# A change to a kernel

A Trainium2 kernel in Tile. Each change is traced through the code before it is run; then its result is given, and at the end why.

## The inputs

From the reference program:

~~~python
D_MODEL = 1024
BATCH = 1
SEQ = 256
DEPTH = 2
CHUNK = 64
HEAD_DIM = 64
QBLOCK = 128
ROPE_THETA = 10000.0
EPS = 1e-6
NEG = -1e30
A_HEADS = 8
IDX_HEADS = 4
IDX_DIM = 64
IDX_TOPK_MAX = 256
B_HEADS = 8
B_PAST_CHUNKS = 8
B_REL_CLIP = 256
C_HEADS = 8
D_HEADS = 8
D_KV_HEADS = 2
D_GROUP = D_HEADS // D_KV_HEADS
D_WINDOW = 128
D_WINDOW_CHUNKS = -(-D_WINDOW // CHUNK)
D_FF = 2816
CONV_WIDTH = 3
N_EVEN = (DEPTH + 1) // 2
N_ODD = DEPTH // 2
EVEN_SPLITS = (A_HEADS * HEAD_DIM, A_HEADS * HEAD_DIM, A_HEADS * HEAD_DIM,
               IDX_HEADS * IDX_DIM, IDX_DIM, IDX_HEADS,
               B_HEADS * HEAD_DIM, B_HEADS * HEAD_DIM, B_HEADS * HEAD_DIM)
ODD_SPLITS = (C_HEADS * HEAD_DIM, C_HEADS * HEAD_DIM, C_HEADS * HEAD_DIM, C_HEADS,
              D_HEADS * HEAD_DIM, D_KV_HEADS * HEAD_DIM, D_KV_HEADS * HEAD_DIM)
EVEN_IN = sum(EVEN_SPLITS)
ODD_IN = sum(ODD_SPLITS)
EVEN_OUT = (A_HEADS + B_HEADS) * HEAD_DIM
DEPTH_2 = 1
CONV_CH = D_MODEL
CONV_K = 31
def setup_inputs(seed=0):
    out = dict(first_inputs(seed))
    for name, value in second_inputs(seed + 1).items():
        if name != "x":
            out[name + "_2"] = value
    return out
def setup_inputs(seed=0):
    import zlib
    import numpy as np
    out = dict(_drawn_inputs(seed))
    spreads = {}
    factors = {'sinks': 8.0,
     'conv_dw_b_2': 8.0,
     'conv_ln_g_2': 3.172,
     'conv_ln_b_2': 26.839,
     'delta_norm_g_2': 3.784,
     'g_pl_2': 23.722,
     'g_pl_proj_2': 9.739,
     'g_ffn_2': 2.715}
    for name, (base, spread) in spreads.items():
        noise = np.random.default_rng([zlib.crc32(name.encode()), seed]).standard_normal(out[name].shape)
        drawn = base * np.exp(spread * noise) if base else spread * noise
        out[name] = jnp.asarray(drawn.astype(out[name].dtype))
    for name, factor in factors.items():
        out[name] = (out[name] * factor).astype(out[name].dtype)
    return out
~~~

## The kernel

This version passes the check below. Parts that the changes do not touch are left out, as marked.

~~~python
from contextlib import ExitStack
import numpy as np
import concourse.bacc as _bacc
import concourse.bass as bass
import concourse.tile as tile
from concourse import mybir
from concourse._compat import with_exitstack
from concourse.bass_utils import run_bass_kernel_spmd
F32 = mybir.dt.float32
FR = mybir.dt.float32r
BF = mybir.dt.bfloat16
I32 = mybir.dt.int32
AF = mybir.ActivationFunctionType
OP = mybir.AluOpType
AX = mybir.AxisListType
PSUM = bass.MemoryType.PSUM
T = 256
D = 1024
DFF = 2816
NEG = -1e30
EPS = 1e-6
LN_EPS = 1e-5
SEQ = """g0 s e g1 k0 k1 h k2 k3 n p0 p1 v0 d0 p2 v1 d1 v2 p3 d2 g2 z0 z1 v3 d3 g3 z2 u0 u1 z3 u2 u3 v4 y0 v5 y1 y2 v6 y3 o
v7 l x0 x1 x2 x3""".split()
NATIVE = ("b0", "a0", "q0", "k0")
XF, XE, XO, XL = 1, 1, 1, 1
XR = 1
P_NAT, P_UP, P_DN, P_OUT, P_ODD = 2, 2, 2, 2, 2
def up_down(up, down):
    s = []
    for i in range(11):
        s += [(up, 0, 8, 256 * i, 256), (up, 0, 8, DFF + 256 * i, 256)]
    for i in range(4):
        s += [(down, k0, nk, 256 * i, 256) for k0, nk in ((0, 8), (8, 7), (15, 7))]
    return s
def weight_spec():
    w8 = lambda n, cols: [(n, 0, 8, c, 256) for c in cols]
    halves = lambda n, k0: [(n, k0, 4, 0, 512), (n, k0, 4, 512, 512)]
    s = [("even_in", 0, 8, 1792, 68)] + w8("even_in", (1536, 1860, 2116, 2372, 2628, 2884, 3140))
    s += w8("even_in", (0, 256, 512, 768, 1024, 1280))
    s += halves("even_out", 4) + halves("even_out", 0)
    s += up_down("up0", "down0")
    s += [("odd_in", 0, 8, 1536, 8)] + w8("odd_in", (1544, 1800, 2056)) + w8("odd_in", range(0, 1536, 256))
    s += halves("odd_out", 4) + halves("odd_out", 0)
    s += up_down("up1", "down1")
    first = {"g": (1024, 0), "k": (3072,), "p": (2048, 4096), "z": (5120,), "x": (6176,), "y": (7200,)}
    for q in SEQ:
        s += w8("in2", [c + 256 * int(q[1]) for c in first.get(q[0], ())])
        if q == "e":
            s += [("in2", 0, 8, 6144, 32)]
        if q == "o":
            s += w8("delta_out", range(0, 1024, 256))
    s += w8("conv_out", range(0, 1024, 256))
    s += w8("o", range(0, 1024, 256))
    u = up_down("up2", "down2")
    s += u[:2] + [("pl_proj", 0, 2, 0, 1024)] + u[2:]
    s += w8("pl_gate", range(0, 1024, 256))
    return s
def columns():
    off, o = {}, 0
    for n, w in (("g_mix0", 8), ("g_mix1", 8), ("g_ffn0", 8), ("g_ffn1", 8), ("g_out", 8), ("g_mix2", 8),
                 ("g_ffn2", 8), ("g_pl", 8), ("cw0", 132), ("cw1", 132), ("cb0", 44), ("cb1", 44),
                 ("dw", 248), ("dwb", 8), ("lng", 8), ("lnb", 8), ("qkvw", 120), ("dng", 1),
                 ("klg", 64), ("klb", 64), ("fb", 8), ("sink", 8), ("alog", 16), ("dtb", 16)):
        off[n] = (o, w)
        o += w
    return off, o
def constants():
    p = np.arange(128)
    c = {}
    c["ident"] = np.eye(128, dtype=np.float32)
    inv = np.float32(1.0) / (np.float32(10000.0) ** (np.arange(0, 64, 2, dtype=np.float32) / np.float32(64)))
    ang = np.arange(T, dtype=np.float32)[:, None] * inv[None, :].astype(np.float32)
    cos, sin = np.cos(ang).astype(np.float32), np.sin(ang).astype(np.float32)
    c["cos"] = np.concatenate([cos, cos], 1).reshape(2, 128, 64).transpose(1, 0, 2).reshape(128, 128)
    c["sin"] = np.concatenate([-sin, sin], 1).reshape(2, 128, 64).transpose(1, 0, 2).reshape(128, 128)
    blocks = ((0, 0), (1, 0), (1, 1))
    chunk = [np.where((k * 128 + p[None, :]) // 64 <= (q * 128 + p[:, None]) // 64, 0.0, NEG) for q, k in blocks]
    win = []
    for q, k in blocks:
        d = (q * 128 + p[:, None]) // 64 - (k * 128 + p[None, :]) // 64
        win.append(np.where((d >= 0) & (d <= 2), 0.0, NEG))
    c["mchunk"] = np.concatenate(chunk, 1)
    c["mwin"] = np.concatenate(win, 1)
    c["mcaus"] = np.where(p[None, :] <= p[:, None], 0.0, NEG)
    c["le"] = (p[:, None] <= p[None, :]) * 1.0
    c["ge"] = (p[:, None] >= p[None, :]) * 1.0
    c["lt"] = (p[:, None] < p[None, :]) * 1.0
    c["gt"] = (p[:, None] > p[None, :]) * 1.0
    c["mf"] = np.where(p[:, None] <= p[None, :], 0.0, NEG)
    c["mb"] = np.where(p[:, None] >= p[None, :], 0.0, NEG)
    lev = []
    a, b = p[:, None] % 64, p[None, :64]
    for e in range(6):
        w = 1 << e
        low = lambda r, c: (r // (2 * w) == c // (2 * w)) & (r // w % 2 == 1) & (c // w % 2 == 0)
        lev += [(a == b) * 1.0 - low(a, b), (a == b) * 1.0 - low(b, a)]
    c["lev"] = np.concatenate(lev, 1)
    return c
CONST_A = ("ident", "cos", "sin", "mcaus", "le", "ge", "lt", "gt", "mf", "mb")
NGAIN = 64
def const_layout():
    c = constants()
    off, o = {}, 0
    for n in CONST_A:
        off[n] = (o, c[n].shape[1])
        o += c[n].shape[1]
    return c, off, o
MMB = 3
WARM = 13
F16 = mybir.dt.float16
WSZ = 8 * 256
class Weights:
    def __init__(self, nc, flat, spec, raw, hi, lo):
        self.nc, self.flat, self.spec = nc, flat, spec
        self.rawp, self.hip, self.lop = raw, hi, lo
        self.i, self.off = 0, 0
        self.extra, self.nraw, self.turn, self.rturn = None, 0, 0, 0
        self.ready = []
    def more(self, pool, n, nraw=0):
        self.extra, self.nraw, self.turn, self.rturn = (pool, n), nraw, 0, 0
    def rings(self):
        if self.extra is None:
            return self.hip, self.lop, {}
        self.turn += 1
        p, n = self.extra
        if (self.turn - 1) % (n + 2) < 2:
            return self.hip, self.lop, {}
        return p, p, {"bufs": n}
    def raw(self, name, t=None):
        n, k0, nk, c0, w = self.spec[self.i]
        assert n == name, (n, name)
        p, kw = self.rawp, {}
        if self.extra is not None and self.nraw:
            self.rturn += 1
            if (self.rturn - 1) % (self.nraw + 2) >= 2:
                p, kw = self.extra[0], {"bufs": self.nraw}
        if t is None:
            t = p.tile([128, WSZ], F32, tag="raw", name=f"raw{self.i}", **kw)
        self.nc.sync.dma_start(t[:, :nk * w], bass.AP(tensor=self.flat.tensor, offset=self.flat.offset + self.off,
                                                      ap=[[nk * w, 128], [1, nk * w]]))
        self.i += 1
        self.off += 128 * nk * w
        return t[:, :nk * w].rearrange("p (k c) -> p k c", k=nk)
    def prepare(self, name, parts=1):
        self.ready.append(self.split(name, parts))
    def split(self, name, parts=1):
        if self.ready:
            return self.ready.pop(0)
        r = self.raw(name)
        nk, w = r.shape[1], r.shape[2]
        hp, lp, kw = self.rings()
        hi = hp.tile([128, WSZ], FR, tag="hi", name=f"hi{self.i}", **kw)[:, :nk * w]
        lo = lp.tile([128, WSZ], FR, tag="lo", name=f"lo{self.i}", **kw)[:, :nk * w]
        hi, lo = (t.rearrange("p (k c) -> p k c", k=nk) for t in (hi, lo))
        n = -(-nk // parts)
        for a in range(0, nk, n):
            b = min(nk, a + n)
            self.nc.scalar.copy(hi[:, a:b], r[:, a:b])
            self.nc.vector.tensor_tensor(lo[:, a:b], r[:, a:b], hi[:, a:b].bitcast(F32), OP.subtract)
        return hi, lo
@with_exitstack
def emit(ctx, tc, A):
    nc = tc.nc
    V, S, PE = nc.vector, nc.scalar, nc.tensor
    pool = lambda name, bufs, **k: ctx.enter_context(tc.tile_pool(name=name, bufs=bufs, **k))
    cp, sp = pool("cp", 1), pool("sp", 1)
    W = Weights(nc, A["wts"], weight_spec(), pool("raw", 2), pool("hi", 2), pool("lo", 2))
    banks = {}
    def phase(stack, name, tags):
        p = stack.enter_context(tc.tile_pool(name=name, bufs=1, space=PSUM))
        banks.clear()
        banks.update({t: (p, t, n) for t, n in tags.items()})
    def bank(tag, name):
        p, tag, n = banks[tag]
        return p.tile([128, 512], F32, tag=tag, name=name, bufs=n)
    poff, npar = columns()
    gain = cp.tile([128, NGAIN], F32, name="gain")
    nc.sync.dma_start(gain, A["gain"])
    h = cp.tile([128, 8, T], F32, name="h")
    for k in range(0, 8, 2):
        nc.sync.dma_start(h[:, k:k + 2], A["xT"][:, k:k + 2])
    hgp = pool("hgp", 1)
    hg = hgp.tile([128, 8, T], F32, tag="hg", name="hg")
    xp = pool("xp", 1)
    new_xs = lambda: xp.tile([128, 8, 512], FR, tag="xs0", name="xs0")
    xs1 = cp.tile([128, 8, 512], FR, name="xs1")
    acc = cp.tile([128, T], F32, name="acc")
    ones = cp.tile([128, 128], F32, name="ones")
    V.memset(ones, 1.0)
    onesm = cp.tile([128, 128], F32, name="onesm")
    V.memset(onesm, 1.0 / D)
    S.activation(acc[:, :1], ones[:, :1], AF.Square)
    _, coff, ncst = const_layout()
    cst = cp.tile([128, ncst], F32, name="cst")
    par = cp.tile([128, npar - NGAIN], F32, name="par")
    C = {n: cst[:, o:o + w] for n, (o, w) in coff.items()}
    Pm = {n: gain[:, o:o + w] if o < NGAIN else par[:, o - NGAIN:o - NGAIN + w] for n, (o, w) in poff.items()}
    ident = C["ident"]
    def mm(out, lhsT, rhs, start=True, stop=True):
        PE.matmul(out, lhsT=lhsT, rhs=rhs, start=start, stop=stop, skip_group_check=True)
    def transpose(out, in_):
        PE.transpose(out, in_, ident)
    def mmA(out, w, xs, m, k0=0, start=True, stop=True, ks=None):
        hi, lo = w
        ks = range(hi.shape[1]) if ks is None else ks
        for n, k in enumerate(ks):
            a, b = hi[:, k, 128 * m:128 * m + 128], lo[:, k, 128 * m:128 * m + 128]
            x = xs(k) if callable(xs) else xs[:, k0 + k]
            mm(out, a, x[:, :T], start and n == 0, False)
            mm(out, a, x[:, T:], False, False)
            mm(out, b, x[:, :T], False, stop and n == len(ks) - 1)
    def mmN(out, raw, x, m):
        n = raw.shape[1]
        for k in range(n):
            mm(out, raw[:, k, 128 * m:128 * m + 128], x[:, k], k == 0, k == n - 1)
    def mmB(out, w, xs, j, c0=0, cn=None):
        hi, lo = w
        nk, cn = hi.shape[1], cn or hi.shape[2]
        for k in range(nk):
            xh, xl = xs[:, k, 128 * j:128 * j + 128], xs[:, k, T + 128 * j:T + 128 * j + 128]
            mm(out, xh, hi[:, k, c0:c0 + cn], k == 0, False)
            mm(out, xh, lo[:, k, c0:c0 + cn], False, False)
            mm(out, xl, hi[:, k, c0:c0 + cn], False, k == nk - 1)
    def split_into(xs_k, src, scale=None):
        if scale is None:
            S.copy(xs_k[:, :T], src)
            V.tensor_tensor(xs_k[:, T:], src, xs_k[:, :T].bitcast(F32), OP.subtract)
        else:
            S.activation(xs_k[:, :T], src, AF.Copy, scale=scale)
            V.scalar_tensor_tensor(xs_k[:, T:], src, scale, xs_k[:, :T].bitcast(F32), OP.mult, OP.subtract)
    def small(n, name, bufs=2):
        return sp.tile([128, n], F32, tag=name, name=name, bufs=bufs)
    def rsqrt(out, m, n):
        t, mh = small(32, "nw_t")[:, :n], small(32, "nw_m")[:, :n]
        V.tensor_scalar(t.bitcast(I32), m.bitcast(I32), 1, None, OP.logical_shift_right)
        V.tensor_scalar(out.bitcast(I32), t.bitcast(I32), -1, 0x5F3759DF, OP.mult, OP.add)
        V.tensor_scalar(mh, m, -0.5, None, OP.mult)
        for _ in range(3):
            V.tensor_tensor(t, out, out, OP.mult)
            V.tensor_tensor(t, t, mh, OP.mult)
            V.scalar_tensor_tensor(out, t, 1.5, out, OP.add, OP.mult)
    def square_acc(k, src, dst, **scale):
        q = dst if k == 0 else sp.tile([128, T], F32, tag="sq", name="sq", bufs=2)
        S.activation(q, src, AF.Square, **scale)
        if k:
            V.tensor_tensor(dst, dst, q, OP.add)
    def mean_cols(a):
        ps = bank("t", "mc")
        for j in range(2):
            mm(ps[:, j:j + 1], a[:, 128 * j:128 * j + 128], onesm[:, 0:1])
        return ps[:, :2]
    def row_bcast(col, name):
        dg = sp.tile([128, T], F32, tag="diag", name="diag", bufs=1)
        for j in range(2):
            V.tensor_scalar(dg[:, 128 * j:128 * j + 128], ident, col[:, j:j + 1], None, OP.mult)
        ps = bank("t", name)
        mm(ps[:, :T], ones, dg)
        return ps[:, :T]
    def rstd_cols(a, eps=EPS):
        m, r = small(2, "rm"), small(2, "rs", 3)
        V.tensor_scalar(m, mean_cols(a), eps, None, OP.add)
        rsqrt(r, m, 2)
        return r
    def rstd_row(r):
        t = sp.tile([128, T], F32, tag="rsb", name="rsb", bufs=2)
        S.copy(t, row_bcast(r, "rb"))
        return t
    def residual(k, ps):
        V.tensor_tensor(h[:, k], h[:, k], ps, OP.add)
        square_acc(k, h[:, k], acc)
    def scaled_xs(rb, keep=False):
        for k in range(8):
            t = hg[:, k] if keep else sp.tile([128, T], F32, tag="xh", name="xh", bufs=2)
            V.tensor_tensor(t, hg[:, k], rb, OP.mult)
            split_into(xs1[:, k], t)
    def pieces_A(name, xs, n, use, parts=None):
        for i in range(n):
            w = W.split(name, parts or P_ODD)
            ps = bank("mm", "mmA")
            for m in range(2):
                mmA(ps[:, T * m:T * m + T], w, xs, m)
            for m in range(2):
                use(2 * i + m, ps[:, T * m:T * m + T])
    def ffn(up, dn, g, conv, beside=None):
        with ExitStack() as st:
            fp = st.enter_context(tc.tile_pool(name=up, bufs=1))
            if XF:
                W.more(fp, XF, XR if conv is not None else 0)
                st.callback(lambda: setattr(W, "extra", None))
            phase(st, up + "p", {"mm": 6, "t": 2})
            def scale(dst, ps):
                V.tensor_tensor(dst.rearrange("p (m t) -> p m t", m=2), ps.rearrange("p (m t) -> p m t", m=2),
                                rb[:, None, :].to_broadcast([128, 2, T]), OP.mult)
            for k in range(8):
                if conv is None:
                    split_into(xs1[:, k], h[:, k], g[:, k:k + 1])
                else:
                    S.activation(hg[:, k], h[:, k], AF.Copy, scale=g[:, k:k + 1])
            rb = rstd_row(rstd_cols(acc))
            hid = fp.tile([128, 22, 512], FR, tag="hid", name="hid")
            for i in range(11):
                src = []
                native = i == 0 and conv is not None
                for q in range(2):
                    ps = bank("mm", "mmU")
                    w = W.raw(up) if native else W.split(up, P_UP)
                    for m in range(2):
                        if native:
                            mmN(ps[:, T * m:T * m + T], w, hg, m)
                        else:
                            mmA(ps[:, T * m:T * m + T], w, xs1, m)
                    src.append(ps)
                if i == 0 and beside is not None:
                    beside()
                if native:
                    scaled_xs(rb)
                if native or conv is None:
                    for q in range(2):
                        t = fp.tile([128, 512], F32, tag=f"cv{q}" if conv is None else "sil", name="uns", bufs=2)
                        scale(t, src[q])
                        src[q] = t
                if conv is not None:
                    cw, cb = conv
                    for q in range(2):
                        a = fp.tile([128, 512], F32, tag=f"cv{q}", name="cv", bufs=2)
# ... lines 327 to 334 left out
                s = fp.tile([128, 512], F32, tag="sil", name="sil", bufs=2)
# ... lines 336 to 341 left out
            for i in range(4):
                ps = bank("mm", "mmD")
                k0 = 0
                for a in range(3):
                    w = W.split(dn, P_DN)
                    for m in range(2):
                        mmA(ps[:, T * m:T * m + T], w, hid, m, k0, a == 0 and m == 0, a == 2)
# ... lines 349 to 351 left out
    QB = ((0, 128), (128, 384))
    def attend(hd, qT, kT, v, logits, ap, y, sink):
# ... lines 354 to 356 left out
        L = logits(hd, ps)
        nm = small(2, "at_nm", 3)
        for j, (a, b) in enumerate(QB):
            V.tensor_reduce(nm[:, j:j + 1], L[:, a:b], AX.X, OP.max, negate=True)
        if sink is not None:
            V.tensor_scalar(nm, nm, sink[1][:, hd:hd + 1], None, OP.min)
        pr = ap.tile([128, 384], F32, tag="at_p", name="at_p", bufs=3)
        sm = small(2, "at_sm", 3)
        for j, (a, b) in enumerate(QB):
            S.activation(pr[:, a:b], L[:, a:b], AF.Exp, bias=nm[:, j:j + 1], accum_out=sm[:, j:j + 1])
        if sink is not None:
            es = small(2, "at_es", 3)
            S.activation(es, nm, AF.Exp, bias=sink[0][:, hd:hd + 1])
# ... lines 370 to 376 left out
        pT = ap.tile([128, 384], F32, tag="at_pT", name="at_pT", bufs=3)
        S.copy(pT, tp[:, :384])
        mm(y, v(0), pT[:, 0:256], True, False)
        mm(y[:, 128:256], v(1), pT[:, 256:384], False, True)
    def attention(qT, kT, vN, logits, ap, ys, k0, kv=lambda hd: hd, sink=None):
        for p in range(4):
            yp = bank("y", "at_y")
            for hd in (2 * p, 2 * p + 1):
                o, c = 64 * (hd % 2), kv(hd)
                attend(hd, qT[o:o + 64, p], kT(hd, o), lambda kb: vN[:, kb, 64 * c:64 * c + 64], logits, ap,
                       yp[o:o + 64, :T], sink)
            split_into(ys[:, k0 + p], yp[:, :T])
    def out_proj(name, ys, first):
        ac = [bank("mm", "mmO") for _ in range(4)]
        dst = lambda m: ac[m // 2][:, T * (m % 2):T * (m % 2) + T]
        for c in range(2):
            w = W.split(name, P_OUT)
            for k in range(4):
                for m in range(4):
                    mmA(dst(4 * c + m), w, ys, m, first, k == 0 and m % 2 == 0, False, ks=[k])
        w = [W.split(name, P_OUT) for _ in range(2)]
        for k in range(2):
            for m in range(8):
                mmA(dst(m), w[m // 4], ys, m % 4, 4 - first, False, False, ks=[k])
        for m in range(8):
            mmA(dst(m), w[m // 4], ys, m % 4, 4 - first, False, True, ks=[2, 3])
            if m % 2:
                residual(m - 1, dst(m - 1))
                residual(m, dst(m))
    def rope(dst, src, nh, ap):
# ... lines 407 to 410 left out
        b = ap.tile([128, 2, 512], F32, tag="rope", name="rope", bufs=1)[:, :, :n]
# ... lines 412 to 419 left out
    def to_feat(dst, src, n):
        for a in range(0, n, 2):
            ps = bank("s", "tf")
            w = min(2, n - a)
            for b in range(w):
                for j in range(2):
                    transpose(ps[:, T * b + 128 * j:T * b + 128 * j + 128], src[:, j, 128 * (a + b):128 * (a + b) + 128])
            S.copy(dst[:, a:a + w], ps[:, :T * w].rearrange("p (a t) -> p a t", a=w))
    def nat(name, xs, *parts):
        w = W.split(name, P_NAT)
        for j in range(2):
            ps = bank("mm", "mmB")
            mmB(ps[:, :w[0].shape[2]], w, xs, j)
            for d, dc, a, n, rr in parts:
                S.activation(d[:, j, dc:dc + n], ps[:, a:a + n], AF.Copy, scale=rr[:, j:j + 1])
    def mask_logits(m, ap):
        def f(hd, ps):
            t = ap.tile([128, 384], F32, tag="at_l", name="at_l", bufs=3)
            V.tensor_tensor(t, ps[:, :384], m, OP.add)
            return t
        return f
# ... lines 441 to 454 left out
    ATT = {"mm": 4, "s": 2, "tr": 1, "y": 1}
    def att_phase(st, name):
        phase(st, name, ATT)
        banks["t"] = banks["s"]
    with ExitStack() as st:
        ap = st.enter_context(tc.tile_pool(name="ev", bufs=1))
        if XE:
            W.more(ap, XE)
            st.callback(lambda: setattr(W, "extra", None))
        att_phase(st, "evp")
        xs0 = new_xs()
        raws = [W.raw("even_in", ap.tile([128, 1024], F32, tag="rope", name="narrow", bufs=1)), W.raw("even_in")]
        nc.sync.dma_start(cst, A["cst"])
        pk, pq = ([t[:, :T], t[:, T:]] for t in (bank("mm", "mmK"), bank("mm", "mmQ")))
        for k in range(8):
            g = Pm["g_mix0"][:, k:k + 1]
            if k % 2:
                S.activation(hg[:, k], h[:, k], AF.Copy, scale=g)
            else:
                V.tensor_scalar(hg[:, k], h[:, k], g, None, OP.mult)
        warm = bank("s", "warm")
        for _ in range(WARM):
            mm(warm[:, :128], ones, ones)
        def idx(ps, raw):
            for k in range(8):
                for j in range(2):
                    mm(ps[j][:, :raw.shape[2]], hg[:, k, 128 * j:128 * j + 128], raw[:, k], k == j == 0, k == 7)
# ... lines 482 to 487 left out
        idx(pq, raws[1])
        W.prepare("even_in", 2)
        r8 = small(2, "r8")
        V.tensor_scalar(r8, r, 0.125, None, OP.mult)
        rb, rb8 = rstd_row(r), ap.tile([128, T], F32, name="rb8")
        V.tensor_scalar(rb8, rb, 0.125, None, OP.mult)
        ki = ap.tile([128, 2, 128], F32, name="ki")
        wi = ap.tile([128, 2, 4], F32, name="wi")
# ... lines 496 to 498 left out
        qin = ap.tile([128, 2, 512], F32, tag="nat", name="qin", bufs=2)[:, :, :256]
# ... lines 500 to 505 left out
        kc = ap.tile([128, 2, 128], F32, name="kc")
# ... lines 507 to 515 left out
        kir = ap.tile([128, 2, 128], F32, name="kir")
        rope(kir[:, :, :64], ki[:, :, :64], 1, ap)
        V.tensor_copy(kir[:, :, 64:], kir[:, :, :64])
        qir = ap.tile([128, 2, 256], F32, name="qir")
        rope(qir, qin, 4, ap)
        qiT = ap.tile([128, 2, T], F32, name="qiT")
        kiT = ap.tile([128, 1, T], F32, name="kiT")
        to_feat(kiT, kir, 1)
        to_feat(qiT, qir, 2)
        sc = ap.tile([128, 384], F32, name="sc")
        nc.sync.dma_start(sc, A["mchunk"])
        so = ap.tile([128, 384], F32, name="so")
        for hd in range(4):
# ... lines 529 to 532 left out
            rl = ap.tile([128, 384], F32, tag="rl", name="rl", bufs=2)
            S.activation(rl, ps[:, :384], AF.Relu)
            for j, (a, b) in enumerate(QB):
                if hd == 0:
                    V.tensor_scalar(so[:, a:b], rl[:, a:b], wi[:, j, hd:hd + 1], None, OP.mult)
                else:
                    V.scalar_tensor_tensor(so[:, a:b], rl[:, a:b], wi[:, j, hd:hd + 1], so[:, a:b], OP.mult, OP.add)
        V.tensor_tensor(sc, sc, so, OP.add)
        qbT = ap.tile([128, 4, T], F32, name="qbT")
        kbT = ap.tile([128, 4, T], F32, name="kbT")
        vb = ap.tile([128, 2, 512], F32, name="vb")
        pieces_A("even_in", xs0, 2, lambda m, ps: V.tensor_tensor(qbT[:, m], ps, rb8, OP.mult))
        pieces_A("even_in", xs0, 2, lambda m, ps: V.tensor_tensor(kbT[:, m], ps, rb, OP.mult))
        for i in range(2):
            nat("even_in", xs0, (vb, 256 * i, 0, 256, r))
        def rel_logits(hd, ps):
            t = ap.tile([128, 384], F32, tag="at_l", name="at_l", bufs=3)
            rb_ = ap.tile([128, 384], F32, tag="relb", name="relb", bufs=2)
            nc.sync.dma_start(rb_, A["relb"][:, hd])
            V.tensor_tensor(t, ps[:, :384], rb_, OP.add)
            return t
        attention(qbT, lambda hd, o: kbT[o:o + 64, hd // 2], vb, rel_logits, ap, xs1, 4)
        mx = ap.tile([128, 2, 8], F32, name="mx8")
        for it in range(8):
# ... lines 557 to 559 left out
        bias = ap.tile([128, 384], F32, name="bias")
        V.tensor_scalar(bias, sc, -2e38, NEG, OP.is_gt, OP.mult)
        qa = ap.tile([128, 2, 512], F32, tag="nat", name="qa", bufs=2)
        ka = ap.tile([128, 2, 512], F32, tag="nat", name="ka", bufs=2)
        qr = ap.tile([128, 2, 512], F32, tag="roped", name="qr")
        kr = ap.tile([128, 2, 512], F32, tag="roped", name="kr")
        qaT = ap.tile([128, 4, T], F32, name="qaT")
        kaT = ap.tile([128, 4, T], F32, name="kaT")
        va = ap.tile([128, 2, 512], F32, name="va")
# ... lines 569 to 576 left out
        for i in range(2):
            nat("even_in", xs0, (va, 256 * i, 0, 256, r))
        attention(qaT, lambda hd, o: kaT[o:o + 64, hd // 2], va, mask_logits(bias, ap), ap, xs1, 0)
        out_proj("even_out", xs1, 4)
    ffn("up0", "down0", Pm["g_ffn0"], (Pm["cw0"], Pm["cb0"]))
    with ExitStack() as st:
        ap = st.enter_context(tc.tile_pool(name="od", bufs=1))
        if XO:
            W.more(ap, XO)
            st.callback(lambda: setattr(W, "extra", None))
        att_phase(st, "odp")
        xs0 = new_xs()
# ... lines 589 to 599 left out
        fc = ap.tile([128, 2, 8], F32, name="fc")
        qd = ap.tile([128, 2, 512], F32, name="qd")
        kd = ap.tile([128, 2, 128], F32, name="kd")
        vd = ap.tile([128, 2, 128], F32, name="vd")
# ... lines 604 to 606 left out
        rb, rb8 = rstd_row(r), ap.tile([128, T], F32, name="rb8")
# ... lines 608 to 610 left out
        qr = ap.tile([128, 2, 512], F32, name="qr")
        kr = ap.tile([128, 2, 128], F32, name="kr")
        kr2 = ap.tile([128, 2, 256], F32, name="kr2")
        qdT = ap.tile([128, 4, T], F32, name="qdT")
        kdT = ap.tile([128, 2, T], F32, name="kdT")
# ... lines 616 to 618 left out
        V.tensor_copy(kr2.rearrange("p j (n e i) -> p (j n) e i", e=2, i=64),
                      kr.rearrange("p j (n i) -> p (j n) i", i=64)[:, :, None, :].to_broadcast([128, 4, 2, 64]))
        to_feat(kdT, kr2, 2)
        nsink = small(8, "nsink", 1)
        V.tensor_scalar(nsink, Pm["sink"], -1.0, None, OP.mult)
        mwin = ap.tile([128, 384], F32, name="mwin")
        nc.sync.dma_start(mwin, A["mwin"])
        attention(qdT, lambda hd, o: kdT[o:o + 64, hd // 4], vd, mask_logits(mwin, ap), ap, xs1, 4,
                  kv=lambda hd: hd // 4, sink=(Pm["sink"], nsink))
        fx = ap.tile([128, 16], F32, name="fx")
        V.tensor_tensor(fx.rearrange("p (j n) -> p j n", j=2), fc,
                        Pm["fb"][:, None, :].to_broadcast([128, 2, 8]), OP.add)
        lf = ap.tile([128, 16], F32, name="lf")
        log1pexp(lf, fx, 16)
        V.tensor_scalar(fx, fx, 0.0, None, OP.min)
        V.tensor_tensor(lf, fx, lf, OP.subtract)
        ps = bank("s", "fq")
        mm(ps[:, 0:8], C["le"], lf[:, 0:8])
        mm(ps[:, 8:16], ones, lf[:, 0:8], True, False)
        mm(ps[:, 8:16], C["le"], lf[:, 8:16], False, True)
        fq = ap.tile([128, 16], F32, name="fq")
        V.tensor_copy(fq, ps[:, :16])
        leo = ap.tile([128, T], F32, name="leo")
        V.tensor_copy(leo[:, :128], C["le"])
        V.tensor_copy(leo[:, 128:], ones)
        fk = ap.tile([128, 8, 384], F32, name="fk")
        for hd in range(8):
            ps = bank("s", "fk")
            mm(ps[:, :T], lf[:, hd:hd + 1].to_broadcast([128, 128]), leo, True, False)
            mm(ps[:, 128:T], lf[:, 8 + hd:9 + hd].to_broadcast([128, 128]), C["le"], False, True)
            V.tensor_tensor(fk[:, hd, 0:128], C["mcaus"], ps[:, :128], OP.subtract)
            S.activation(fk[:, hd, 128:256], ps[:, :128], AF.Copy, scale=-1.0)
            V.tensor_tensor(fk[:, hd, 256:384], C["mcaus"], ps[:, 128:T], OP.subtract)
        qcT = ap.tile([128, 4, T], F32, name="qcT")
        kcT = ap.tile([128, 4, T], F32, name="kcT")
        vc = ap.tile([128, 2, 512], F32, name="vc")
        pieces_A("odd_in", xs0, 2, lambda m, ps: V.tensor_tensor(qcT[:, m], ps, rb8, OP.mult))
        pieces_A("odd_in", xs0, 2, lambda m, ps: V.tensor_tensor(kcT[:, m], ps, rb, OP.mult))
        for i in range(2):
            nat("odd_in", xs0, (vc, 256 * i, 0, 256, r))
        def forget_logits(hd, ps):
            t = ap.tile([128, 384], F32, tag="at_l", name="at_l", bufs=3)
            for j, (a, b) in enumerate(QB):
                V.scalar_tensor_tensor(t[:, a:b], ps[:, a:b], fq[:, 8 * j + hd:8 * j + hd + 1], fk[:, hd, a:b],
                                       OP.add, OP.add)
            return t
        attention(qcT, lambda hd, o: kcT[o:o + 64, hd // 2], vc, forget_logits, ap, xs1, 0)
        out_proj("odd_out", xs1, 4)
    ffn("up1", "down1", Pm["g_ffn1"], (Pm["cw1"], Pm["cb1"]))
    with ExitStack() as st:
        dp = st.enter_context(tc.tile_pool(name="dp", bufs=1))
        phase(st, "dpp", {"mm": MMB, "t": 4 - MMB, "a0": 1, "b0": 1, "a1": 1, "b1": 1})
        lev = dp.tile([128, 6, 128], F16, name="lev")
        nc.sync.dma_start(lev, A["lev"])
        g12 = small(8, "g12", 1)
        V.tensor_tensor(g12, Pm["g_out"], Pm["g_mix2"], OP.mult)
        acc2 = dp.tile([128, T], F32, name="acc2")
        for k in range(8):
            S.activation(hg[:, k], h[:, k], AF.Copy, scale=g12[:, k:k + 1])
            square_acc(k, h[:, k], acc2, scale=Pm["g_out"][:, k:k + 1])
        m2, r12 = small(2, "m2"), small(2, "r12")
        V.tensor_scalar(m2, mean_cols(acc), EPS, EPS, OP.add, OP.mult)
        V.tensor_tensor(m2, m2, mean_cols(acc2), OP.add)
        rsqrt(r12, m2, 2)
        rb12 = rstd_row(r12)
        rb1 = rstd_row(rstd_cols(acc))
        beta = dp.tile([128, 2, 16], F32, name="beta")
        gl = dp.tile([128, 32], F32, name="gl")
        gneg, gsuf = dp.tile([128, 32], F32, name="gneg"), dp.tile([128, 32], F32, name="gsuf")
        scaled = []
        def decays():
            raw = W.raw("in2")
            ab = dp.tile([128, 2, 32], F32, name="ab")
            psab = [bank("mm", "mmK") for _ in range(2)]
            for j in range(2):
                for k in range(8):
                    mm(psab[j][:, :32], hg[:, k, 128 * j:128 * j + 128], raw[:, k], k == 0, k == 7)
            for j in range(2):
                S.activation(ab[:, j], psab[j][:, :32], AF.Copy, scale=1.0 if scaled else r12[:, j:j + 1])
            S.activation(beta, ab[:, :, 16:], AF.Exp, scale=-1.0)
            V.tensor_scalar(beta, beta, 1.0, None, OP.add)
            V.reciprocal(beta, beta)
            gx = dp.tile([128, 32], F32, name="gx")
            V.tensor_tensor(gx.rearrange("p (j n) -> p j n", j=2), ab[:, :, :16],
                            Pm["dtb"][:, None, :].to_broadcast([128, 2, 16]), OP.add)
            ga = small(16, "ga", 1)
            S.activation(ga, Pm["alog"], AF.Exp)
            log1pexp(gl, gx, 32)
            V.tensor_scalar(gx, gx, 0.0, None, OP.max)
            V.tensor_tensor(gl, gl, gx, OP.add)
            gl3 = gl.rearrange("p (j n) -> p j n", j=2)
            V.scalar_tensor_tensor(gl3, gl3, -1.0, ga[:, None, :].to_broadcast([128, 2, 16]), OP.mult, OP.mult)
            ps = bank("t", "gc")
            for d, (inc, exc) in enumerate((("le", "gt"), ("ge", "lt"))):
                for j in range(2):
                    c = 16 * j + 8 * d
                    mm(ps[:, c:c + 8], C[inc], gl[:, c:c + 8])
                    mm(ps[:, 32 + c:40 + c], C[exc], gl[:, c:c + 8])
            V.tensor_scalar(gneg, ps[:, 0:32], -1.0, None, OP.mult)
            V.tensor_copy(gsuf, ps[:, 32:64])
        mbf = dp.tile([128, 3, 128], BF, name="mbf")
        for i, n in enumerate(("ident", "mf", "mb")):
            V.tensor_copy(mbf[:, i], C[n])
        V.tensor_scalar(Pm["dw"], Pm["dw"], 0.5, None, OP.mult)
        id16 = dp.tile([128, 128], F16, name="id16")
        V.tensor_copy(id16, ident)
        qT = dp.tile([128, 8, T], F32, name="qT")
        kT = dp.tile([128, 8, T], F32, name="kT")
        vN = dp.tile([128, 8, T], F32, name="vN")
        oT = qT
        cv = dp.tile([128, 8, T], F32, name="cv")
        one1 = ones[:, 0:1]
        qe, ke = dp.tile([128, 16], F32, name="qe"), dp.tile([128, 16], F32, name="ke")
        oss = dp.tile([128, 16], F32, name="oss")
        kn = dp.tile([128, 16], F32, name="kn")
        yd1 = dp.tile([128, 4, 512], FR, name="yd1")
        dwh = Pm["dw"]
        dls = ExitStack()
        dl = dls.enter_context(tc.tile_pool(name="dl", bufs=1))
        def decay(hd):
            e = dl.tile([128, 768], F32, tag=f"E{hd % 2}", name="E", bufs=2)
            for d in range(2):
                tri = C["le"] if d == 0 else C["ge"]
                col = [16 * j + 8 * d + hd for j in range(2)]
                row = [gl[:, c:c + 1].to_broadcast([128, 128]) for c in col]
                ps = bank("t", "ge")
                blocks = ((0, 1, gsuf), (0, 0, gneg), (1, 1, gneg)) if d == 0 else \
                    ((0, 0, gneg), (1, 1, gneg), (1, 0, gsuf))
                for b, (s, c, bias) in enumerate(blocks):
# ... lines 748 to 751 left out
                for b, (s, c, bias) in enumerate(blocks):
                    S.activation(e[:, 384 * d + 128 * b:384 * d + 128 * b + 128], ps[:, 128 * b:128 * b + 128], AF.Exp,
                                 bias=bias[:, col[s]:col[s] + 1])
            return e
        def proj(key):
            native = key in NATIVE
            w = W.raw("in2") if native else W.split("in2", 2)
            ps = bank("mm", "mmA")
            for m in range(2):
                if native:
                    mmN(ps[:, T * m:T * m + T], w, hg, m)
                else:
                    mmA(ps[:, T * m:T * m + T], w, xs1, m)
            return ps
        def qkv_piece(i, t, fin):
            ps = proj("qkv"[t] + str(i))
            if not scaled:
                u = dp.tile([128, 512], F32, tag="sg", name="qu")
                rows(u, ps)
                ps = u
            for m in range(2):
# ... lines 773 to 775 left out
                y = dp.tile([128, T], F32, tag="qy", name="qy", bufs=2)
# ... lines 777 to 782 left out
        def sums(dst, i, to, a, b):
            ps = []
            def f(m, y):
                S.activation(dst[:, 2 * i + m], y, AF.Silu)
                q = sp.tile([128, T], F32, tag="sq", name="sq", bufs=2)
                S.activation(q, dst[:, 2 * i + m], AF.Square)
                if m == 0:
                    ps.append(bank("t", "ss"))
                for j in range(2):
                    mm(ps[0][:, 2 * j + m:2 * j + m + 1], q[:, 128 * j:128 * j + 128], one1)
                if m == 1:
                    V.tensor_scalar(to[:, 4 * i:4 * i + 4], ps[0][:, :4], a, b, OP.mult, OP.add)
            return f
        def value(i):
            def f(m, y):
                v = dp.tile([128, T], F32, tag="vt", name="vt", bufs=2)
                S.activation(v, y, AF.Silu)
                ps = bank("t", "vtr")
                for j in range(2):
                    transpose(ps[:, 128 * j:128 * j + 128], v[:, 128 * j:128 * j + 128])
                for j in range(2):
                    c = 4 * i + 2 * j + m
                    S.activation(vN[:, 2 * i + m, 128 * j:128 * j + 128], ps[:, 128 * j:128 * j + 128], AF.Copy,
                                 scale=kn[:, c:c + 1])
            return f
        def norms():
            kr = dp.tile([128, 16], F32, name="kr")
            rsqrt(kr, ke, 16)
            bk, n, x, y = (dp.tile([128, 32], F32, name=f"ln_{c}") for c in "bnxy")
# ... lines 812 to 835 left out
        def r4(t):
            return t.rearrange("p (d a b) -> p d a b", d=2, a=2)
        def lv(L):
            return lev[:, L].rearrange("p (d b) -> p d b", d=2)[:, :, None, :].to_broadcast([128, 2, 2, 64])
# ... lines 840 to 842 left out
        invs = [dl.tile([128, 512], BF, name=f"inv{n}") for n in range(4)]
        for t in invs:
            V.memset(t, 0.0)
        def inverse(hd, u16, out):
            m = hd % 2
            turn = [0]
            def nxt(name):
                turn[0] += 1
                return bank(("a", "b")[turn[0] % 2] + str(m), name)
            def at(t, b, q):
                return t[half[q], 64 * b:64 * b + 64]
            X = XT = None
            for L in range(6):
                ps = nxt("ivp")
                for b, q in blocks64:
                    mm(at(ps, b, q), u16[half[q], 128 * b + 64 * q:128 * b + 64 * q + 64],
                       id16[half[q], half[q]] if X is None else at(X, b, q))
                Z = dl.tile([128, 256], F16, tag=f"Z{m}", name="Z", bufs=2)
                V.tensor_tensor(r4(Z), r4(ps[:, :256]), lv(L), OP.mult)
                if L == 0:
                    X = Z
                else:
# ... lines 865 to 867 left out
                    X = dl.tile([128, 256], F16, tag=f"X{m}", name="X", bufs=2)
                    S.copy(X, px[:, :256])
                py = nxt("ivy")
                for b, q in blocks64:
                    mm(at(py, b, q), at(Z, b, q), id16[half[q], half[q]] if XT is None else at(XT, b, q))
                if L < 5:
                    XT = dl.tile([128, 256], F16, tag=f"XT{m}", name="XT", bufs=2)
# ... lines 875 to 879 left out
            P = dl.tile([128, 256], BF, tag=f"P{m}", name="P", bufs=1)
# ... lines 881 to 893 left out
        def delta(hd, e):
# ... lines 895 to 899 left out
            U = dl.tile([128, 768], F32, tag=f"U{m}", name="U", bufs=1)
# ... lines 901 to 908 left out
            u16 = dl.tile([128, 512], F16, tag=f"u16{m}", name="u16", bufs=1)
            S.copy(u16, Ud)
            XT = invs[hd % 4]
            inverse(hd, u16, XT)
            vh = vN[:, hd]
            ws = dl.tile([128, 512], F32, tag=f"ws{m}", name="ws", bufs=1)
            def solve(dst, rhs, blk):
                r16 = dl.tile([128, T], BF, tag=f"r16{m}", name="r16", bufs=1)
                S.copy(r16, rhs)
                acc = bank(f"a{m}", "sv")
                for it in range(3):
# ... lines 920 to 927 left out
                    r16 = dl.tile([128, T], BF, tag=f"r16{m}", name="r16", bufs=1)
# ... lines 929 to 933 left out
            rf = dl.tile([128, T], F32, tag=f"rf{m}", name="rf", bufs=1)
# ... lines 935 to 941 left out
            q = sp.tile([128, T], F32, tag="sq", name="sq", bufs=2)
# ... lines 943 to 949 left out
        cpad = xp.tile([128, 8, T + 30], F32, tag="xs0", name="cpad")
        V.memset(cpad[:, :, 0:15], 0.0)
        V.memset(cpad[:, :, T + 15:], 0.0)
        def rows(dst, ps):
            V.tensor_tensor(dst.rearrange("p (m t) -> p m t", m=2), ps.rearrange("p (m t) -> p m t", m=2),
                            rb12[:, None, :].to_broadcast([128, 2, T]), OP.mult)
        def glu(i):
            pb = proj(f"b{i}")
            sg = dp.tile([128, 512], F32, tag="sg", name="sg")
            if not scaled:
                rows(sg, pb)
            S.activation(sg, pb if scaled else sg, AF.Tanh, scale=0.5)
            if f"t{i}" in SEQ:
                scale_input()
# ... lines 964 to 966 left out
            if scaled:
                V.scalar_tensor_tensor(out, s3, 1.0, p3, OP.add, OP.mult)
            else:
                V.scalar_tensor_tensor(s3, s3, 1.0, rb12[:, None, :].to_broadcast([128, 2, T]), OP.add, OP.mult)
                V.tensor_tensor(out, s3, p3, OP.mult)
        def scale_input():
            scaled_xs(rb12, True)
            scaled.append(1)
        def conv31(k):
            cw = dwh[:, 31 * k:31 * k + 31]
            S.activation(cv[:, k], cpad[:, k, 15:15 + T], AF.Identity, scale=cw[:, 15:16], bias=Pm["dwb"][:, k:k + 1])
            for t in range(31):
                if t != 15:
                    V.scalar_tensor_tensor(cv[:, k], cpad[:, k, t:t + T], cw[:, t:t + 1], cv[:, k], OP.mult, OP.add)
        def conv31_pe(k):
            cw = dwh[:, 31 * k:31 * k + 31]
            wh = dp.tile([128, 31], FR, tag="cwh", name="cwh")
            wl = dp.tile([128, 31], F32, tag="cwl", name="cwl")
            S.copy(wh, cw)
            V.tensor_tensor(wl, cw, wh.bitcast(F32), OP.subtract)
            cs = dp.tile([128, 2, T + 30], FR, tag="ccs", name="ccs")
# ... lines 988 to 990 left out
            for t in range(31):
                dg = dp.tile([128, 2, 128], FR, tag="cdg", name="cdg", bufs=2)
# ... lines 993 to 998 left out
        def keys(i):
            qkv_piece(i, 1, sums(kT, i, ke, 1.0, EPS))
        def projections(i):
            E[i] = [decay(2 * i + m) for m in range(2)]
            qkv_piece(i, 0, sums(qT, i, qe, EPS * 128, EPS * EPS * 128))
            qkv_piece(i, 2, value(i))
        zs, tb, E = kT, vN, {}
        def gate(i, dst, func, scale):
            w = W.split("in2", 2)
            ps = bank("mm", "mmA")
            for m in range(2):
                mmA(ps[:, T * m:T * m + T], w, xs1, m)
            for m in range(2):
                S.activation(dst[:, 2 * i + m], ps[:, T * m:T * m + T], func, scale=scale)
        yds = {}
        def yd(hd):
            if not yds:
                yds[0], yds[1] = hgp.tile([128, 4, 512], FR, tag="hg", name="yd0"), yd1
            return yds[hd // 4][:, hd % 4]
        def o_norm(i):
            s = slice(4 * i, 4 * i + 4)
            om, oms = small(4, "om"), small(4, "oms")
            V.scalar_tensor_tensor(om, oss[:, s], 1.0 / 128, qe[:, s], OP.mult, OP.add)
            rsqrt(oms, om, 4)
            for m in range(2):
                t = zs[:, 2 * i + m]
                V.tensor_tensor(t, oT[:, 2 * i + m], t, OP.mult)
                V.tensor_tensor(t, row_bcast(oms[:, m:m + 3:2], "orb"), t, OP.mult)
                split_into(yd(2 * i + m), t)
        def o_branch():
            def gate_delta(m, ps):
                V.scalar_tensor_tensor(tb[:, m], tb[:, m], 1.0, ps, OP.add, OP.mult)
            pieces_A("delta_out", yd, 4, gate_delta, 2)
            return hgp.tile([128, 8, T], F32, tag="hg", name="tg")
        def conv_norm():
# ... lines 1034 to 1036 left out
            mu = sp.tile([128, T], F32, tag="xh2", name="mu", bufs=2)
# ... lines 1038 to 1043 left out
            for k in range(8):
                t = sp.tile([128, T], F32, tag="xh", name="xh", bufs=2)
                V.scalar_tensor_tensor(t, cv[:, k], Pm["lng"][:, k:k + 1], lrb, OP.mult, OP.mult)
                t2 = sp.tile([128, T], F32, tag="xh2", name="xh2", bufs=2)
# ... lines 1048 to 1050 left out
        for q in SEQ:
            i = int(q[1:] or 0)
            if q[0] == "g":
                glu(i)
# ... lines 1055 to 1087 left out
        yos = st.enter_context(tc.tile_pool(name="dq", bufs=1)).tile([128, 8, 512], FR, name="yos")
        def gate_conv(m, ps):
            V.scalar_tensor_tensor(tg[:, m], tg[:, m], 1.0, ps, OP.add, OP.mult)
            V.tensor_tensor(tg[:, m], tg[:, m], tb[:, m], OP.add)
            split_into(yos[:, m], tg[:, m], 0.5)
        pieces_A("conv_out", ycs, 4, gate_conv, 2)
        pieces_A("o", yos, 4, residual)
    with ExitStack() as st:
        dp = st.enter_context(tc.tile_pool(name="fin", bufs=1))
        pl = dp.tile([128, 2, D], F32, name="pl")
        def project():
            buf = xp.tile([128, 2048], F32, tag="xs0", name="buf")
            pT = buf[:, 0:512].rearrange("p (k t) -> p k t", k=2)
            gpl, junk = buf[:, 512:1536], buf[:, 1536:2048]
            pxs = dp.tile([128, 2, 512], FR, name="pxs")
            nc.sync.dma_start(pT, A["pT"])
            nc.sync.dma_start(gpl, A["g_plp"])
            for k in range(2):
                split_into(pxs[:, k], pT[:, k])
            w = W.split("pl_proj")
            for j in range(2):
                sq2 = small(2, "plsq")
# ... lines 1110 to 1122 left out
        dp = st.enter_context(tc.tile_pool(name="fin2", bufs=1))
        if XL:
            W.more(dp, XL)
        gfin = dp.tile([128, D], F32, name="gfin")
# ... lines 1127 to 1133 left out
        xo, xg = dp.tile([128, 2, D], F32, name="xo"), dp.tile([128, 2, D], F32, name="xg")
        fs = [small(4, f"fs{j}", 1) for j in range(2)]
        for i in range(4):
            w = W.split("pl_gate", P_UP)
            c = slice(256 * i, 256 * i + 256)
            for j in range(2):
                ps = bank("mm", "mmF")
                mmB(ps[:, :256], w, xs0, j)
                t = dp.tile([128, 256], F32, tag="fsg", name="fsg", bufs=2)
# ... lines 1143 to 1148 left out
                junk = dp.tile([128, 256], F32, tag="junk", name="junk", bufs=2)
# ... lines 1150 to 1159 left out
def host(x, norm_mix_g, norm_ffn_g, norm_out_g, even_w_in, even_w_out, idx_k_ln_g, idx_k_ln_b, rel_bias, odd_w_in,
# ... lines 1161 to 1169 left out
    wts = np.concatenate([
        mats[n][128 * k0:128 * (k0 + nk), c0:c0 + w].reshape(nk, 128, w).transpose(1, 0, 2).ravel()
        for n, k0, nk, c0, w in weight_spec()])
    feat = lambda a: np.asarray(a).reshape(-1, 128).T
    taps = lambda a: np.asarray(a).T.reshape(-1, 128, a.shape[0]).transpose(1, 0, 2).reshape(128, -1)
    rep = lambda a: np.broadcast_to(np.asarray(a).reshape(1, -1), (128, np.asarray(a).size))
    par = {"g_mix0": feat(norm_mix_g[0]), "g_mix1": feat(norm_mix_g[1]), "g_ffn0": feat(norm_ffn_g[0]),
           "g_ffn1": feat(norm_ffn_g[1]), "g_out": feat(norm_out_g), "g_mix2": feat(g_mix_2[0]),
# ... lines 1178 to 1186 left out
    cd, coff, _ = const_layout()
# ... lines 1188 to 1190 left out
    for b, (q, k) in enumerate(((0, 0), (1, 0), (1, 1))):
        qq, kk = q * 128 + p[:, None], k * 128 + p[None, :]
        ok = kk // 64 <= qq // 64
        relb[:, :, 128 * b:128 * b + 128] = np.where(ok[:, None, :], rb[:, qq - kk + 256].transpose(1, 0, 2), NEG)
    c = lambda a: np.ascontiguousarray(a, np.float32)
    tok = lambda a: c(np.asarray(a).reshape(T, -1, 128).transpose(2, 1, 0))
    return {"wts": wts, "gain": c(pa[:, :NGAIN]), "par": c(pa[:, NGAIN:]), "cst": c(np.concatenate([cd[k] for k in CONST_A], 1)), "mchunk": c(cd["mchunk"]), "mwin": c(cd["mwin"]),
            "lev": cd["lev"].astype(np.float16).reshape(128, 6, 128), "relb": relb, "xT": tok(x[0]), "pT": tok(p_2[0, 0]),
            "g_plp": c(rep(g_pl_proj_2[0])), "g_fin": c(rep(g_final_2))}
def kernel(x, norm_mix_g, norm_ffn_g, norm_out_g, even_w_in, even_w_out, idx_k_ln_g, idx_k_ln_b, rel_bias, odd_w_in,
# ... lines 1201 to 1206 left out
    A = {n: nc.dram_tensor(f"in_{n}_dram", a.shape, mybir.dt.from_np(a.dtype), kind="ExternalInput").ap()
         for n, a in ins.items()}
    A["out"] = nc.dram_tensor("out_0_dram", (T, D), F32, kind="ExternalOutput").ap()
# ... lines 1210 to 1214 left out
~~~

## The check

Each version is built for the chip and then run in the instruction-level simulator with its race detector on. The run must end, and the outputs must be finite and agree with the reference within bounds. A version can fail by a data race, a semaphore race, a deadlock, NaN or inf, wrong values, a read of memory that it has not written, or a refusal by the build. The simulator fills memory that was never written with NaN and refuses most reads of bytes that still belong to an earlier tile. Tile gives a tile its slot at its first write; tiles of one tag take their slots in the order in which the code first writes them, while other ready work may be reordered; a deadlock over slots is found when the kernel is built.

## Change 1, to the kernel above

~~~diff
--- before.py
+++ after.py
@@ -23,6 +23,7 @@
 SEQ = """g0 s e g1 k0 k1 h k2 k3 n p0 p1 v0 d0 p2 v1 d1 v2 p3 d2 g2 z0 z1 v3 d3 g3 z2 u0 u1 z3 u2 u3 v4 y0 v5 y1 y2 v6 y3 o
 v7 l x0 x1 x2 x3""".split()
 NATIVE = ("b0", "a0", "q0", "k0")
+PREP = ("b1", "a1")
 XF, XE, XO, XL = 1, 1, 1, 1
 XR = 1
 P_NAT, P_UP, P_DN, P_OUT, P_ODD = 2, 2, 2, 2, 2
@@ -43,9 +44,15 @@
     s += [("odd_in", 0, 8, 1536, 8)] + w8("odd_in", (1544, 1800, 2056)) + w8("odd_in", range(0, 1536, 256))
     s += halves("odd_out", 4) + halves("odd_out", 0)
     s += up_down("up1", "down1")
-    first = {"g": (1024, 0), "k": (3072,), "p": (2048, 4096), "z": (5120,), "x": (6176,), "y": (7200,)}
+    first = {"g": "ba", "k": "k", "p": "qv", "z": "z", "x": "x", "y": "y"}
+    col = {"a": 0, "b": 1024, "q": 2048, "k": 3072, "v": 4096, "z": 5120, "x": 6176, "y": 7200}
+    piece = lambda key: w8("in2", [col[key[0]] + 256 * int(key[1])])
+    for key in PREP:
+        s += piece(key)
     for q in SEQ:
-        s += w8("in2", [c + 256 * int(q[1]) for c in first.get(q[0], ())])
+        for c in first.get(q[0], ""):
+            if c + q[1] not in PREP:
+                s += piece(c + q[1])
         if q == "e":
             s += [("in2", 0, 8, 6144, 32)]
         if q == "o":
@@ -143,10 +150,10 @@
         self.off += 128 * nk * w
         return t[:, :nk * w].rearrange("p (k c) -> p k c", k=nk)
     def prepare(self, name, parts=1):
-        self.ready.append(self.split(name, parts))
+        self.ready.append(self.new(name, parts))
     def split(self, name, parts=1):
-        if self.ready:
-            return self.ready.pop(0)
+        return self.ready.pop(0) if self.ready else self.new(name, parts)
+    def new(self, name, parts):
         r = self.raw(name)
         nk, w = r.shape[1], r.shape[2]
         hp, lp, kw = self.rings()
@@ -676,6 +683,8 @@
         for k in range(8):
             S.activation(hg[:, k], h[:, k], AF.Copy, scale=g12[:, k:k + 1])
             square_acc(k, h[:, k], acc2, scale=Pm["g_out"][:, k:k + 1])
+        for _ in PREP:
+            W.prepare("in2", 2)
         m2, r12 = small(2, "m2"), small(2, "r12")
         V.tensor_scalar(m2, mean_cols(acc), EPS, EPS, OP.add, OP.mult)
         V.tensor_tensor(m2, m2, mean_cols(acc2), OP.add)
~~~

### Trace

1. The hunks in order.
 - `PREP = ("b1", "a1")`: a new module constant.
 - `weight_spec`: `first` now maps to letters and `col` gives the start columns. The pieces of `PREP` go at the head of the `in2` entries and are skipped at their old place. This sets the DRAM order of `wts` and the order in which `raw` walks it.
 - `prepare` calls `new` directly. `split` pops `ready` or calls `new`, whose body is the old body of `split`. Tags `raw`, `hi` and `lo` are involved.
 - In the delta phase, after the eight `g12` copies, `W.prepare("in2", 2)` runs twice. It makes two `raw` DMAs, two `hi` tiles and two `lo` tiles. No new pool, PSUM bank or tag appears.

2. Do the columns still match? Old `g` was `(1024, 0)`, and "ba" gives `col["b"]` 1024 and `col["a"]` 0. Old `k` 3072 is the same. Old `p` `(2048, 4096)` is now "qv", 2048 and 4096. `z` 5120, `x` 6176 and `y` 7200 are unchanged. For i=3, g3 gives b3 at 1024+768=1792 and a3 at 768, as before. The columns agree.

3. Could a `SEQ` entry without a digit, or a letter that is now a key of `col`, go wrong? For "s", "e", "h", "n", "o" and "l", `first.get` returns "", so the inner loop has no trips and `q[1]` is never evaluated. "v0" to "v7" look up "v" in `first`, which has no such key, and add nothing. "e" still adds `("in2", 0, 8, 6144, 32)`, and "o" still adds `delta_out`. The test `c + q[1] not in PREP` compares "b1" as a whole string. Only g1's two pieces match, so each occurs once and the total length is unchanged.

4. Do the host packing and the device walk agree? `wts` is concatenated over the same `weight_spec()` that `emit` passes to `Weights`, and `raw` advances `off` by `128 * nk * w` per entry. Both sides follow the new order, so what remains is whether the calls come in that order.

5. The call order against the list. The new list after down1 is b1, a1, b0, a0, e(32), k0, k1, k2, k3, and so on.
 - Calls: the two `prepare`s take b1 and a1.
 - `glu(0)`: `proj("b0")` is in `NATIVE`, so `W.raw("in2")` takes b0. The companion a0 is also native and takes a0. The a-side call sits in the left-out lines of `glu`; the former spec order b, a describes it.
 - "s" calls `scale_input`, which reads no weights. `decays` takes one raw entry, width 32, matching `raw[:, k]` into `psab[j][:, :32]`.
 - `glu(1)`: b1 is not native, so `split("in2", 2)` pops the first ready pair, b1; the a-side pops a1.
 - k0 is native and goes through `raw`. k1 goes through `split` with `ready` empty, so `new` takes k1.
 The last entries, x3 and then `conv_out`, are reached with the same counts. FIFO `pop(0)` keeps b before a.

6. Could another `split` steal the ready pairs before `glu(1)`? Between the `prepare`s and g1, the printed code holds `mean_cols`, `rstd_row`, the memsets, `invs`, `glu(0)`, `scale_input` and `decays`. None of these calls `split`. The native pieces go through `W.raw`, which never looks at `ready`. The dispatcher lines after `glu(i)` are left out, so which other calls stand there cannot be read.

7. Does the second `prepare` really make a second piece? With the old body it would have popped the first pair and appended it again. The diff makes it call `new`, which always loads. `ready` then holds two pairs, as step 5 needs. For the even section's `prepare("even_in", 2)`, `ready` starts empty in the printed lines, so `new` does what `split` did there.

8. Is there a slot cycle? `hi` and `lo` have 2 buffers each. The callback of `ffn("up1", ...)` set `extra` to None, so `rings` returns the base pools. The b1 and a1 tiles take both slots of each tag once the last down1 matmuls have read the earlier tiles, and those matmuls need nothing from the delta phase. The next `hi` tile is k1's, written after g1's matmuls in code order, so it waits only on earlier work. Between them, `glu(0)`, `scale_input` and `decays` need no `hi` or `lo`.

9. And the `raw` ring of 2? b1 and a1 fill it. b0 waits for b1's `scalar.copy` and `vector` subtract. Those need only the b1 DMA and the `hi` and `lo` slots, which step 8 frees. a0 waits likewise on a1. The 32-column tile waits for `mmN` on b0, and k0's waits for `mmN` on a0. No wait points forward. In the code the `lev` DMA precedes them and depends on earlier work only.

10. The engine neighbours. The new ScalarE copies and VectorE subtracts come after `square_acc` and before the `m2` operations; they touch only the W tiles. With `parts=2` and nk=8, n=4, so slices 0:4 and 4:8 cover the tile fully. Every byte of `hi` and `lo` that `mmA` reads (k 0 to 7, columns 0 to 255) is written. The operands are SBUF fp32/float32r in the same form as `split`'s, and no PSUM is involved. Tile orders the writes against the later matmuls through its tracked accesses. The subtract has two SBUF inputs, both starting at partition 0, so the different-quadrant hazard the Trainium skill describes for VectorE does not arise.

11. The DMA side: does the reordered stream misplace bytes? Each entry is a contiguous run of nk*w elements per partition. b1 and a1 are 2048 each, equal to `WSZ`. The 32-wide entry needs 256. All are in bounds.

12. The values. The weights and arithmetic of each piece are unchanged. `glu(1)` runs after "s", so `xs1` holds the scaled input as before. Accumulation flags are untouched. No space is added, since every tile uses existing rings.

13. Weighing. No fault was found in the printed lines. The riskiest access is `glu(1)` reading pairs loaded long before, across four raw calls. It is closed by `self.ready.pop(0)` together with the moved b1, a1 entries in `weight_spec`, and by the two-deep `hi`/`lo` rings having no taker in between. The residual risk is in the left-out dispatcher and `glu` lines. The forecast is a pass.

Verdict before the run: it passes the check (chance of passing: 91 in 100).

### Result

The version passed the check.

## Why change 1 passed

A near version was refused by the build:

~~~text
AssertionError: matmul output free dimension mismatch: expected 256 (rhs free dimension), but got 32
  line 1220, in kernel: emit(tc, A)
  line 1067, in emit: decays()
  line 704, in decays: mm(psab[j][:, :32], hg[:, k, 128 * j:128 * j + 128], raw[:, k], k == 0, k == 7)
  line 208, in mm: PE.matmul(out, lhsT=lhsT, rhs=rhs, start=start, stop=stop, skip_group_check=True)
~~~

From that version to this one:

~~~diff
--- before.py
+++ after.py
@@ -151,8 +151,8 @@
         return t[:, :nk * w].rearrange("p (k c) -> p k c", k=nk)
     def prepare(self, name, parts=1):
-        self.ready.append(self.split(name, parts))
+        self.ready.append(self.new(name, parts))
     def split(self, name, parts=1):
-        if self.ready:
-            return self.ready.pop(0)
+        return self.ready.pop(0) if self.ready else self.new(name, parts)
+    def new(self, name, parts):
         r = self.raw(name)
         nk, w = r.shape[1], r.shape[2]
~~~

The easiest place to break is the second of the two new `W.prepare("in2", 2)` calls. `raw` hands out weights strictly in `weight_spec` order, so each prepared piece must consume exactly one entry. `self.ready.append(self.new(name, parts))` guarantees that: `new` always calls `raw`, whatever `ready` holds. The calls therefore take b1 and a1, `glu(0)` takes b0 and a0, and `decays` meets the 32-wide entry. `split` at g1 then pops b1 and a1 in order.

In the near version `prepare` called `self.split`. The second call found `ready` holding b1, popped it and appended it again, so only one entry had been consumed. `raw` stood one entry behind: `glu(0)` received a1 and b0, and `decays` received a0, 256 wide. All carry the name "in2", so `assert n == name` cannot notice. The message gives just that: rhs free dimension 256 against `psab[j][:, :32]`, 32. The rule that the two widths must agree comes from the message; the slip of one entry follows from the code.

Slots also hold: `hi` and `lo` have two buffers each, and the printed code makes no further tile of those tags until the g1 pieces have been popped.

On a chip. No chip run of this version is shown, and a pass in the simulator leaves that open.

The trace in hindsight. The forecast was right. Step 7 decided it: it saw that the old body "would have popped the first pair and appended it again", which is the near version's fault. Step 5's entry-by-entry walk supplies the other half.

One count is false. Step 13 says "across four raw calls"; between the `prepare` calls and the g1 pops there are three, for b0, a0 and the 32-wide entry. Nothing rests on it.

Step 5 took the a-side calls of `glu` from the former order, and step 6 left the dispatcher open; both rested on left-out lines. The pass, together with the near version's width of 256 at `decays`, settles that order and that no other `split` takes the pairs first.

To carry over. When a prefetch helper that was called once at a time is called twice in a row over a sequential stream, check that each call consumes a new entry instead of returning one already queued, and count the entries up to the next one of a different width.
